# A change to a kernel

A Trainium2 kernel in Tile. Each change is traced through the code before it is run; then its result is given, and at the end why.

## The inputs

From the reference program:

~~~python
D_MODEL = 1024
BATCH = 1
SEQ = 512
DEPTH = 1
HEAD_DIM = 64
ROPE_THETA = 500000.0
ROT_DIM = HEAD_DIM // 4
Q_BLOCK = 128
NEG_INF = -1e30
DIFF_HEADS = 4
DIFF_QK_DIM = HEAD_DIM
DIFF_V_DIM = 2 * HEAD_DIM
MLA_HEADS = 8
MLA_Q_RANK = 384
MLA_KV_RANK = 256
MLA_NOPE_DIM = 64
MLA_ROPE_DIM = 32
MLA_V_DIM = 64
DIL_PATTERNS = ((128, 1), (512, 4), (2048, 16))
DIL_GROUPS = len(DIL_PATTERNS)
DIL_HEADS = 4
DIL_QK_DIM = HEAD_DIM
DIL_V_DIM = 2 * HEAD_DIM
BRANCH_A = DIFF_HEADS * DIFF_V_DIM
BRANCH_B = MLA_HEADS * MLA_V_DIM
BRANCH_C = DIL_HEADS * DIL_V_DIM
N_BRANCHES = 3
IN_SIZES = (DIFF_HEADS * 2 * DIFF_QK_DIM, DIFF_HEADS * 2 * DIFF_QK_DIM, DIFF_HEADS * DIFF_V_DIM,
            MLA_Q_RANK, MLA_KV_RANK, MLA_ROPE_DIM,
            DIL_GROUPS * DIL_HEADS * DIL_QK_DIM, DIL_GROUPS * DIL_HEADS * DIL_QK_DIM,
            DIL_GROUPS * DIL_HEADS * DIL_V_DIM,
            N_BRANCHES * D_MODEL)
IN_WIDTH = int(sum(IN_SIZES))
N_EXPERTS = 16
TOP_K = 2
~~~

The reference program's inputs, by name, type and shape:

~~~text
x: float32 [1, 512, 1024]
positions: int32 [1, 512]
ln_in_g: float32 [1024]
ln_in_b: float32 [1024]
w_in: float32 [1, 1024, 8352]
b_gate: float32 [1, 3072]
lam_q1: float32 [1, 64]
lam_k1: float32 [1, 64]
lam_q2: float32 [1, 64]
lam_k2: float32 [1, 64]
diff_norm_g: float32 [1, 128]
mla_q_norm_g: float32 [1, 384]
mla_kv_norm_g: float32 [1, 256]
w_mla_qb: float32 [1, 384, 768]
w_mla_kvb: float32 [1, 256, 1024]
w_branch_a: float32 [1, 512, 1024]
w_branch_b: float32 [1, 512, 1024]
w_branch_c: float32 [1, 512, 1024]
w_out: float32 [1, 1024, 1024]
ln1_g: float32 [1, 1024]
ln1_b: float32 [1, 1024]
router_w: float32 [1024, 16]
router_bias: float32 [16]
w_exp_gate: float32 [1, 16, 1024, 256]
w_exp_up: float32 [1, 16, 1024, 256]
w_exp_down: float32 [1, 16, 256, 1024]
w_sh_gate: float32 [1, 1024, 256]
w_sh_up: float32 [1, 1024, 256]
w_sh_down: float32 [1, 256, 1024]
ln2_g: float32 [1, 1024]
ln2_b: float32 [1, 1024]
~~~

## The kernel

This version passes the check below. Parts that the changes do not touch are left out, as marked.

~~~python
import math
from contextlib import ExitStack
import concourse.bass as bass
import concourse.tile as tile
from concourse import mybir
from concourse._compat import with_exitstack
import concourse._compat as _compat
def _warn_once_fixed(msg, *args, **kwargs):
    pass
_compat.warn_once_per_call_stack = _warn_once_fixed
_compat.log.warn_once_per_call_stack = _warn_once_fixed
try:
    import concourse.bass as _b
    _b.log.warn_once_per_call_stack = _warn_once_fixed
except Exception:
    pass
F32 = mybir.dt.float32
FR = mybir.dt.float32r
BF = mybir.dt.bfloat16
I32 = mybir.dt.int32
AF = mybir.ActivationFunctionType
OP = mybir.AluOpType
AX = mybir.AxisListType
PSUM = bass.MemoryType.PSUM
DRAM = bass.MemoryType.DRAM
D = 1024
S = 512
NT = 4
KB = 8
NE = 16
NL = 2
CAP = 128
ALPHA = 2.0 ** 0.25
LAM_INIT = 0.8 - 0.6 * math.exp(-0.0)
WCH = 2048
# ... lines 36 to 41 stand in the diff
        self.stop, self.dbg, self.cap = stop, dbg or {}, cap
        self.alt = 0
    def dump(self, name, ap):
        if name in self.dbg:
            self.nc.sync.dma_start(self.dbg[name], ap)
    def recip_sqrt(self, pool, v, eps, n):
        steps = self.recip_sqrt_steps(pool, v, eps, n)
        while True:
            try:
                next(steps)
            except StopIteration as r:
                return r.value
    def recip_sqrt_steps(self, pool, v, eps, n):
        nc = self.nc
        ve = pool.tile([128, n], F32, name="rs_v", bufs=4)
        y = pool.tile([128, n], F32, name="rs_y", bufs=4)
        t = pool.tile([128, n], F32, name="rs_t", bufs=4)
        nc.vector.tensor_scalar(ve, v, float(eps), None, op0=OP.add)
        nc.scalar.activation(y, ve, AF.Sqrt)
        yield
        nc.vector.reciprocal(y, y)
# ... lines 63 to 67 left out
        nc.vector.scalar_tensor_tensor(y, t, 1.5, y, op0=OP.add, op1=OP.mult)
# ... lines 69 to 75 left out
    def slot_tile(self, kind):
        n = self.wn[kind]
        self.wn[kind] = (n + 1) % sum(b[kind] for _, *b in self.wps)
        for pool, *b in self.wps:
# ... lines 80 to 82 left out
    def wpools(self, wlen, *pools):
        self.wlen, self.wps, self.wn = wlen, list(pools), [0, 0, 0]
    def wstart(self, src, n):
        raw = self.slot_tile(0)
        self.nc.sync.dma_start(raw[:, :n], src)
        return raw
    def wsplit(self, raw, n, steps=1):
        hi, lo = self.slot_tile(1), self.slot_tile(2)
        for i in range(0, n, n // steps):
            cs = slice(i, i + n // steps)
            self.split(hi[:, cs], lo[:, cs], raw[:, cs])
        return hi, lo
    def wload(self, src, n):
        return self.wsplit(self.wstart(src, n), n)
    def split(self, hi, lo, src):
        nc = self.nc
        nc.scalar.activation(hi, src, AF.Copy)
        nc.vector.tensor_sub(lo, src, hi.bitcast(F32))
    def evac(self, out, src):
        self.alt ^= 1
        if self.alt:
            self.nc.scalar.activation(out, src, AF.Copy)
        else:
            self.nc.vector.tensor_copy(out, src)
    def mm_bank(self):
        return self.ps.tile([128, 512], F32, name="mm", bufs=2)
    def tr_bank(self):
        return self.ps.tile([128, 512], F32, name="tr", bufs=2)
    def sc_bank(self):
        return self.ps.tile([128, 512], F32, name="sc", bufs=2)
    def pv_bank(self):
        return self.ps.tile([128, 512], F32, name="pv", bufs=1)
    def consts(self):
# ... lines 116 to 118 left out
        self.wp = self.wctx.enter_context(tc.tile_pool(name="w", bufs=2))
        self.wpools(1024, (self.wp, 2, 3, 3))
        self.ps = ctx.enter_context(tc.tile_pool(name="psum", bufs=1, space=PSUM))
        self.dp = ctx.enter_context(tc.tile_pool(name="dram", bufs=1, space=DRAM))
# ... lines 123 to 127 left out
        nc.gpsimd.iota(self.jp, pattern=[[1, 128]], base=0, channel_multiplier=-1)
# ... lines 129 to 132 left out
    def rope_tables(self):
        nc, cp = self.nc, self.cp
        W = 24
# ... lines 136 to 142 left out
        sh = [128, NT, W]
# ... lines 144 to 212 left out
        nc.vector.reduce_sum(sm, pr, axis=AX.X)
# ... lines 214 to 221 left out
    def ln_norm(self, pool, x, gb):
        nc = self.nc
        st = pool.tile([128, 2, 6], F32, name="ln_st", bufs=2)
        for i in range(2):
            nc.vector.bn_stats(st[:, i, :], x[:, i * 512:(i + 1) * 512])
        mv = pool.tile([128, 2], F32, name="ln_mv", bufs=2)
        nc.vector.bn_aggr(mv, st)
        rs = self.recip_sqrt(pool, mv[:, 1:2], 1e-5, 1)
        nm = pool.tile([128, 1], F32, name="ln_nm", bufs=2)
        nc.vector.scalar_tensor_tensor(nm, mv[:, 0:1], -1.0, rs, op0=OP.mult, op1=OP.mult)
        nc.scalar.activation(x, x, AF.Identity, scale=rs, bias=nm)
        nc.vector.tensor_mul(x, x, gb[:, 0])
        nc.gpsimd.tensor_add(x, x, gb[:, 1])
# ... lines 235 to 244 left out
    def ln_in(self):
        nc, tc, a = self.nc, self.tc, self.a
        self.xctx = ExitStack()
        xp = self.xctx.enter_context(tc.tile_pool(name="xnT", bufs=1, side="right", reuse_waits="tile"))
        self.xh = xp.tile([128, KB, S], FR, name="xh")
        self.xl = xp.tile([128, KB, S], FR, name="xl")
        self.octx = ExitStack()
        self.op = self.octx.enter_context(tc.tile_pool(name="outs", bufs=1, side="right", reuse_waits="tile"))
        self.xn_dram = self.dp.tile([NT, 128, D], F32, name="xn_dram")
        with tc.tile_pool(name="ln0", bufs=1) as lp:
            xs = []
# ... lines 256 to 260 left out
            gb = lp.tile([128, 2, D], F32, name="gb")
# ... lines 262 to 267 left out
    def proj(self, src, ncols, use):
        n = 4 * ncols
        W = [[t[:, :n].rearrange("p (k n) -> p k n", k=4) for t in self.wload(src[:, i * n:(i + 1) * n], n)]
# ... lines 271 to 280 left out
    def rope(self, q, nh, off, half, coff):
        g = self.nc.gpsimd
        sh = [128, NT, nh, half]
        cs = self.cos[:, :, None, coff:coff + half].to_broadcast(sh)
        sn = self.sin[:, :, None, coff:coff + half].to_broadcast(sh)
        x1 = q[:, :, :, off:off + half]
# ... lines 287 to 293 left out
        g.tensor_tensor(x1, t[0], t[1], op=OP.subtract)
# ... lines 295 to 298 left out
        return self.ap.tile([128, S], FR, name="T", bufs=16)
# ... lines 300 to 326 left out
        def use(c2, p):
            if n_u:
                self.evac(qf[:, 2 * c2:2 * c2 + 2, :w], p[:, :, :w])
            for i, V in enumerate(v_tiles):
                sl = slice(w + 128 * i, w + 128 * (i + 1))
                self.split(V[:, 0, 2 * c2:2 * c2 + 2, :], V[:, 1, 2 * c2:2 * c2 + 2, :], p[:, :, sl])
# ... lines 333 to 342 left out
        nc.scalar.activation(out, src, AF.Exp, bias=nmax, scale=scale, accum_out=sm)
# ... lines 344 to 386 left out
        for half in range(2):
# ... lines 388 to 420 left out
        nc.scalar.activation(sq, ms, AF.Ln, bias=self.eps6)
        nc.scalar.activation(sq, sq, AF.Exp, scale=-0.5)
# ... lines 423 to 432 left out
        def use(c2, p):
            cs = slice(2 * c2, 2 * c2 + 2)
            self.evac(t[:, cs], p[:, :, :t.shape[2]])
            if i == 1:
                self.evac(self.kr[:, cs], p[:, :, 128:160])
# ... lines 438 to 449 left out
        rs = self.recip_sqrt(self.ap, ss[:, 0:2].rearrange("p a b -> p (a b)"), 1e-6, 2 * NT)
# ... lines 451 to 453 left out
    def latent_T(self):
        nc = self.nc
        self.lat = []
        for b in range(5):
            src, o = ((self.cq, 0), (self.cq, 1), (self.cq2, 0), (self.ckv, 0), (self.ckv, 1))[b]
# ... lines 459 to 466 left out
    def b_proj(self, pr):
        nc = self.nc
        lat = self.lat
        src = self.a["w_mla"][pr]
# ... lines 471 to 492 left out
    def attn_b(self, pr, i, prj):
        nc = self.nc
        qf, kf, V = prj
        scale = 96 ** -0.5
        qk = []
        for src in (qf, kf):
# ... lines 499 to 506 left out
        for half in range(2):
            pth, ptl = self.pt_tiles()
            for l in range(2):
# ... lines 510 to 512 left out
                mx = self.small(1, "mx")
                nc.vector.reduce_max(mx, sc, axis=AX.X)
                nm = self.small(1, "nm")
# ... lines 516 to 532 left out
    def attn_c(self, h, q, k, Vs):
        nc = self.nc
        pv = self.pv_bank()
        for half in range(2):
            pth, ptl = self.pt_tiles()
            g0 = [t[:, :1024].rearrange("p (k n) -> p k n", k=NT) for t in (pth, ptl)]
            g12 = [t[:, 1024:].rearrange("p (g n) -> p g n", g=2) for t in (pth, ptl)]
            for l in range(2):
                c = 2 * half + l
                sl = slice(c * 128, (c + 1) * 128)
                s0 = self.sc_bank()
                for v in range(2):
                    nc.tensor.matmul(s0, q[0][v][:, sl], k[0][0], start=(v == 0), stop=(v == 1))
                s1 = self.sc_bank()
# ... lines 547 to 551 left out
                mx = self.small(2, "mx2")
# ... lines 553 to 558 left out
                nm = self.small(1, "nm")
# ... lines 560 to 569 left out
            hs = slice(half * 256, (half + 1) * 256)
# ... lines 571 to 587 left out
    def attention(self):
# ... lines 589 to 591 left out
        with tc.tile_pool(name="attn", bufs=1, reuse_waits="tile") as self.ap, \
                tc.tile_pool(name="qf", bufs=1, reuse_waits="tile") as self.qp:
# ... lines 594 to 602 left out
    def side_weights(self, src):
        raw = self.wp.tile([128, 1024], F32, name="graw", bufs=1)
# ... lines 605 to 608 left out
    def gm_bank(self):
        return self.ps.tile([128, 512], F32, name="gm", bufs=1)
# ... lines 611 to 618 left out
        nc.scalar.activation(t, p, AF.Tanh, scale=0.5, bias=self.hbg[:, n:n + 1])
# ... lines 620 to 623 left out
    def branch_out(self, e, k):
        raw = self.ap.tile([128, S], F32, name="gt", bufs=2)
# ... lines 626 to 629 left out
    def branch_mm(self, p, j, w, outs, ks):
        cs = slice(j % 2 * 128, (j % 2 + 1) * 128)
        w = [t[:, :1024].rearrange("p (k n) -> p k n", k=4) for t in w]
        for k in ks:
            self.mm3(p, w[0][:, k, cs], w[1][:, k, cs], *outs[k], k == 0, k == 3)
    def gated(self, p, t, u=None):
        self.nc.vector.scalar_tensor_tensor(t, t, 1.0, p, op0=OP.add, op1=OP.mult)
# ... lines 637 to 654 left out
    def last_branch(self):
# ... lines 656 to 660 left out
        def begin(j):
# ... lines 662 to 667 left out
            else:
                g[j] = [self.ap.tile([128, S], F32, name="gt", bufs=2) for _ in range(2)]
# ... lines 670 to 673 left out
        for j in range(3):
            begin(j)
        for j in range(8):
            self.branch_mm(p[j], j, w[j // 2], outs, range(3, 4))
            t, u = g[j]
            nc.vector.scalar_tensor_tensor(t, t, 1.0, p[j], op0=OP.add, op1=OP.mult)
            (nc.vector if j > 5 else nc.gpsimd).tensor_add(t, t, u)
            nc.scalar.activation(self.xh[:, j], t, AF.Copy, scale=0.5)
            nc.vector.scalar_tensor_tensor(self.xl[:, j], t, 0.5, self.xh[:, j].bitcast(F32), op0=OP.mult,
                                           op1=OP.subtract)
            if j + 3 < 8:
                begin(j + 3)
    def mix(self):
        nc, tc, a = self.nc, self.tc, self.a
        def pool(name, ctx=self.ctx, **kw):
            return ctx.enter_context(tc.tile_pool(name=name, bufs=1, reuse_waits="tile", **kw))
        self.lnp = pool("ln")
        self.xp = pool("xT")
        xp = pool("x1")
        self.x1 = [xp.tile([128, D], F32, name=f"x1{c}") for c in range(NT)]
# ... lines 694 to 700 stand in the diff
            raw = [self.wstart(a["w_out"][q], WCH) for q in range(4)]
        for c in range(NT):
# ... lines 703 to 708 stand in the diff
            p = self.mm_bank()
            sl = slice(c * 128, (c + 1) * 128)
            for kb in range(KB):
                self.mm3(p[:, :256], self.xh[:, kb, sl], self.xl[:, kb, sl], W[q][0][:, kb], W[q][1][:, kb], kb == 0,
# ... lines 713 to 749 stand in the diff
        nc.gpsimd.dma_start(rw, a["router_w"])
        self.rhl = rp.tile([128, KB, 32], FR, name="rhl")
        nc.vector.tensor_copy(self.rhl[:, :, 0:16], rw)
        nc.vector.tensor_sub(self.rhl[:, :, 16:32], rw, self.rhl[:, :, 0:16].bitcast(F32))
        self.rb = rp.tile([128, NE], F32, name="rb")
# ... lines 755 to 761 stand in the diff
        nc.vector.tensor_scalar(self.Lm, self.jp, 0.0, None, op0=OP.is_gt)
# ... lines 763 to 771 stand in the diff
        for c in range(NT):
            nc.vector.tensor_copy(self.tk[:, c, 0:1], pi)
# ... lines 774 to 785 stand in the diff
            nc.tensor.matmul(p[:, :16], xl[:, kb], self.rhl[:, kb, 0:16], start=False, stop=(kb == KB - 1))
# ... lines 787 to 904 stand in the diff
                                     self.rkm[:, :, e, None].to_broadcast([128, NT, 128]), op=OP.is_equal)
        return oh
    def gather_ix(self, oh):
        p = self.pv_bank()
        for c in range(NT):
            self.nc.tensor.matmul(p[:, :2], oh[:, c], self.tk[:, c], start=(c == 0), stop=(c == NT - 1))
        return p
    def gather_rows(self, p):
        nc = self.nc
        f = self.ep.tile([128, 1], F32, name="ixf", bufs=3)
        nc.vector.reduce_sum(f, p[:, :2], axis=AX.X)
        ix = self.ep.tile([128, 1], I32, name="ix", bufs=3)
        nc.vector.tensor_copy(ix, f)
        xg = self.ep.tile([128, D], F32, name="xg", bufs=3)
        nc.gpsimd.indirect_dma_start(out=xg, out_offset=None, in_=self.x1_dram,
                                     in_offset=bass.IndirectOffsetOnAxis(ap=ix[:, :1], axis=0))
        return xg
    def x_T(self, x, pool=None):
        xh, xl = [(pool or self.xp).tile([128, KB, 128], FR, name=n, bufs=2) for n in ("xgh", "xgl")]
        self.to_T(x, 0, xh, xl)
        return xh, xl
    def ffn_in(self, xh, xl, W):
        p = self.mm_bank()
        for kb in range(KB):
            w = [t.rearrange("p (k n) -> p k n", k=4) for t in W[kb // 4]]
            self.mm3(p, xh[:, kb], xl[:, kb], w[0][:, kb % 4], w[1][:, kb % 4], kb == 0, kb == KB - 1)
        return p
    def ffn_act(self, p):
        nc = self.nc
        h = self.xp.tile([128, 256], F32, name="h", bufs=2)
        nc.scalar.activation(h, p[:, :256], AF.Silu)
        nc.vector.tensor_mul(h, h, p[:, 256:])
        return h
    def ffn_hT(self, h):
        nc = self.nc
        t = self.tr_bank()
        for k in range(2):
            nc.tensor.transpose(t[:, k * 128:(k + 1) * 128], h[:, k * 128:(k + 1) * 128], self.idf)
        hh = self.xp.tile([128, 2, 128], FR, name="hh", bufs=3)
        hl = self.xp.tile([128, 2, 128], FR, name="hl", bufs=3)
        self.split(hh, hl, t[:, :256].rearrange("p (a b) -> p a b", a=2))
        return hh, hl
    def ffn_out(self, hT, w, use):
        w = [t.rearrange("p (k n) -> p k n", k=2) for t in w]
        for half in range(2):
            y = self.sc_bank()
            cs = slice(half * 512, (half + 1) * 512)
            for k in range(2):
                self.mm3(y, hT[0][:, k], hT[1][:, k], w[0][:, k, cs], w[1][:, k, cs], k == 0, k == 1)
            use(half, y)
    def ffn(self, xh, xl, W, use):
        self.ffn_out(self.ffn_hT(self.ffn_act(self.ffn_in(xh, xl, W))), W[2], use)
    def ffn_weights(self, src):
        return [self.wload(src[i], WCH) for i in range(3)]
    def overflow(self):
        nc, a = self.nc, self.a
        with self.tc.For_i(0, NE, 1) as e:
            g = self.ep.tile([128, NT], F32, name="over_g", bufs=1)
            nc.sync.dma_start(g, self.over_dram[bass.ds(e, 1)].rearrange("e p c -> p (e c)"))
            W = self.ffn_weights([a["w_exp"][bass.ds(e, 1), i].rearrange("e p n -> p (e n)") for i in range(3)])
            for c in range(NT):
                x = self.ep.tile([128, D], F32, name="xg", bufs=3)
                nc.sync.dma_start(x, self.x1_dram[c * 128:(c + 1) * 128])
                xh, xl = self.x_T(x)
                def use(half, y):
# ... lines 970 to 982 stand in the diff
                self.yl[e] = (t[:, :D], t[:, D:])
                def use(half, y):
                    cs = slice(half * 512, (half + 1) * 512)
                    self.split(self.yl[e][0][:, cs], self.yl[e][1][:, cs], y)
            else:
                ys = self.ep2.tile([128, D], F32, name="ys", bufs=2)
                def use(half, y):
                    nc.scalar.activation(ys[:, half * 512:(half + 1) * 512], y, AF.Copy)
# ... lines 991 to 1009 stand in the diff
                split(nxt, 0)
            if e + 3 < NE:
                oh = self.gather_oh(e + 3)
            if e == 1:
                self.pctx.close()
                self.ep2 = self.ctx.enter_context(self.tc.tile_pool(name="ex2", bufs=1, reuse_waits="tile"))
            late = e + 3 - NL if NE <= e + 3 < NE + NL else None
            if late is not None:
                oh = self.last_oh(late)
            h = self.ffn_act(p)
            if nxt:
                xT[nxt] = self.x_T(xg.pop(nxt))
            if e:
                out(e - 1)
            if nxt is None:
                rows = self.back()
            hT[e] = self.ffn_hT(h)
            if late is not None:
                self.last_T(late, oh)
            elif oh is not None:
                oh = self.gather_ix(oh)
            if nxt:
                split(nxt, 1)
            if oh is not None and late is None:
                xg[e + 3] = self.gather_rows(oh)
        self.combine(rows, range(2))
        out(NE - 1)
        self.combine(rows, range(2, NT))
        self.yt = {(0, half): self.to_tokens(0, half) for half in range(2)}
    def back(self):
        rows = []
        for c in range(NT):
            ys = self.slot_tile(0 if c < 3 else 1).bitcast(F32).rearrange("p (k n) -> p k n", k=2)
            for k in range(2):
                self.nc.gpsimd.indirect_dma_start(
                    out=ys[:, k], out_offset=None, in_=self.ys_dram,
                    in_offset=bass.IndirectOffsetOnAxis(ap=self.slot[k][:, c:c + 1], axis=0))
            rows.append(ys)
        return rows
    def combine(self, rows, tiles):
        nc = self.nc
        for c in tiles:
            x = self.x1[c]
            for k in range(2):
                y, w = rows[c][:, k], self.w[k][:, c:c + 1]
                if c == NT - 1:
                    nc.scalar.activation(y, y, AF.Copy, scale=w)
                    nc.gpsimd.tensor_add(x, x, y)
                else:
                    nc.vector.scalar_tensor_tensor(x, y, w, x, op0=OP.mult, op1=OP.add)
    def last_oh(self, e):
        nc = self.nc
        w = self.ep2.tile([128, NT, 128], F32, name="ohw", bufs=1)
        for c in range(NT):
            nc.vector.tensor_scalar(w[:, c], self.itf, self.rkm[:, c, e, None], self.wlast[:, e - NE + NL, c, None],
                                    op0=OP.is_equal, op1=OP.mult)
        return w
    def last_T(self, e, w):
# ... lines 1068 to 1070 left out
        self.ohT[e] = [self.ep2.tile([128, S], FR, name=f"oh{k}{e}") for k in "hl"]
        self.split(*self.ohT[e], p)
    def to_tokens(self, c, half):
        y = (self.mm_bank() if half else self.sc_bank()) if c else self.pv_bank() if half else self.gm_bank()
        ts, cs = slice(c * 128, (c + 1) * 128), slice(half * 512, (half + 1) * 512)
        for e in range(NE - NL, NE):
            oh, ys = self.ohT[e], self.yl[e]
            self.mm3(y, oh[0][:, ts], oh[1][:, ts], ys[0][:, cs], ys[1][:, cs], e == NE - NL, e == NE - 1)
        return y
    def ln2(self, gb):
        nc = self.nc
        out = self.a["out"].rearrange("(i c) d -> c i d", c=NT)
        chain, scale = {}, {}
        for c in range(NT + 1):
            small, big = chain.get(c - 1, iter(())), scale.get(c - 2, iter(()))
            if c < NT:
                st = self.lnp.tile([128, 2, 6], F32, name="ln_st", bufs=2)
                x = self.x1[c]
                chain[c] = self.ln_chain(x, st)
                scale[c] = self.ln_scale(x, gb, out[c], c == NT - 1)
            for half in range(2):
                if c < NT:
                    cs = slice(half * 512, (half + 1) * 512)
                    y = self.yt.pop((c, half), None)
                    nc.vector.tensor_add(x[:, cs], x[:, cs], self.to_tokens(c, half) if y is None else y)
                    self.step(small, 2)
                    nc.vector.bn_stats(st[:, half, :], x[:, cs])
# ... lines 1098 to 1104 left out
        self.step(scale[NT - 1], 99)
    def step(self, ops, n):
        for _ in range(n):
            next(ops, None)
    def ln_chain(self, x, st):
        nc = self.nc
        mv = self.lnp.tile([128, 2], F32, name="ln_mv", bufs=2)
        nc.vector.bn_aggr(mv, st)
        yield
        rs = yield from self.recip_sqrt_steps(self.lnp, mv[:, 1:2], 1e-5, 1)
        nm = self.lnp.tile([128, 1], F32, name="ln_nm", bufs=2)
        nc.vector.scalar_tensor_tensor(nm, mv[:, 0:1], -1.0, rs, op0=OP.mult, op1=OP.mult)
        for i in range(2):
            cs = slice(i * 512, (i + 1) * 512)
            nc.scalar.activation(x[:, cs], x[:, cs], AF.Identity, scale=rs, bias=nm)
    def ln_scale(self, x, gb, out, last):
        nc = self.nc
        for i in range(2):
            cs = slice(i * 512, (i + 1) * 512)
            nc.vector.tensor_mul(x[:, cs], x[:, cs], gb[:, 0, cs])
            (nc.vector if last else nc.gpsimd).tensor_add(x[:, cs], x[:, cs], gb[:, 1, cs])
            if last:
                nc.sync.dma_start(out[:, cs], x[:, cs])
            if i == 0:
                yield
        if not last:
# ... lines 1131 to 1143 stand in the diff
                              skip_runtime_bounds_check_because="a count of tokens")
        with tc.If(most > self.cap):
            self.overflow()
        with tc.manual_schedule():
            self.ln2(gb2)
@with_exitstack
def hybrid_encoder_kernel(ctx: ExitStack, tc: tile.TileContext, a, stop=None, dbg=None, cap=CAP):
    b = Body(ctx, tc, a, stop, dbg, cap)
    b.consts()
    with tc.tile_pool(name="t0", bufs=1) as b.t0:
        b.ln_in()
        b.vectors()
        b.rope_tables()
        b.masks()
    b.attention()
    b.mix()
    b.dump("x1", b.x1_dram)
    b.moe()
def layout(inp):
    import numpy as np
    i = {k: np.asarray(v) for k, v in inp.items()}
    r = {}
    r["x"] = i["x"].reshape(S, D)
# ... lines 1167 to 1169 left out
    r["ln_in"] = np.stack([i["ln_in_g"], i["ln_in_b"]]).reshape(1, 2 * D)
    w = i["w_in"][0].reshape(KB, 128, -1)
    def blk(*parts):
        b = np.concatenate([w[:, :, o:o + n] for o, n in parts], axis=2)
# ... lines 1174 to 1184 left out
    g0 = 5280
    r["w_gate"] = np.stack([blk((g0 + 128 * n, 128)) for n in range(24)])
# ... lines 1187 to 1192 left out
    r["w_mla"] = np.concatenate([qb.transpose(2, 1, 0, 3).reshape(4, 128, 576), kvb], axis=2)
    r["b_gate"] = i["b_gate"][0].reshape(24, 128).T
    r["diff_norm_g"] = i["diff_norm_g"][0].reshape(128, 1)
    r["mla_q_norm_g"] = i["mla_q_norm_g"][0].reshape(3, 128).T
    r["mla_kv_norm_g"] = i["mla_kv_norm_g"][0].reshape(2, 128).T
# ... lines 1198 to 1200 left out
    r["w_out"] = i["w_out"][0].reshape(KB, 128, 4, 256).transpose(2, 1, 0, 3).reshape(4, 128, 2048)
    r["ln1"] = np.stack([i["ln1_g"][0], i["ln1_b"][0]]).reshape(1, 2 * D)
    r["ln2"] = np.stack([i["ln2_g"][0], i["ln2_b"][0]]).reshape(1, 2 * D)
    r["router_w"] = i["router_w"].reshape(KB, 128, NE).transpose(1, 0, 2).reshape(128, KB * NE)
    r["router_bias"] = i["router_bias"].reshape(1, NE)
    def gated(g, u, d):
        n = g.shape[0]
        gu = np.concatenate([g, u], axis=2).reshape(n, 2, 4, 128, 512).transpose(0, 1, 3, 2, 4).reshape(n, 2, 128, WCH)
# ... lines 1209 to 1227 left out
~~~

## The check

Each version is built for the chip and then run in the instruction-level simulator with its race detector on. The run must end, and the outputs must be finite and agree with the reference within bounds. A version can fail by a data race, a semaphore race, a deadlock, NaN or inf, wrong values, a read of memory that it has not written, or a refusal by the build. The simulator fills memory that was never written with NaN and refuses most reads of bytes that still belong to an earlier tile. Tile gives a tile its slot at its first write; tiles of one tag take their slots in the order in which the code first writes them, while other ready work may be reordered; a deadlock over slots is found when the kernel is built.

## Change 1, to the kernel above

~~~diff
--- before.py
+++ after.py
@@ -36,6 +36,8 @@
 NEG = -1e30
 THETA = 500000.0
 PLAN = "P0 P1 S0 A0 P2 S2 A1 P3 P4 S3 A2 P5 S5 A3 L0 L1 L2 N T Q0 H0 H1 Q1 H2 H3 Q2 H4 H5 Q3 H6 H7 P6 P7 S6 P8 S7 P9 C0 P10 S9 P11 S10 P12 C1 P13 S12 P14 S13 P15 C2 P16 S15 P17 S16 C3"
+ORDER = ("P20 P30 P21 P31 a0 P22 g0 P32 a1 T0 g1 P23 R0 a2 T1 P33 b g2 w a3 R1 g3 T2 s0 G0 R2 q T3 R3 r f0 G1 h0 G2 k o0 "
+         "i0 o1 i1 o2 i2 f1 h1 G3 f2 D0 h2 l f3 D1 h3 s1 D2 D3")
 class Body:
     def __init__(self, ctx, tc, a, stop=None, dbg=None, cap=CAP):
         self.ctx, self.tc, self.nc, self.a = ctx, tc, tc.nc, a
@@ -694,7 +696,7 @@
         self.wp = pool("w2")
         self.wpools(WCH, (self.wp, 2, 5, 5))
         self.pctx = ExitStack()
-        xp2 = pool("xT2", self.pctx)
+        self.xp2 = pool("xT2", self.pctx)
         gctx = ExitStack()
         self.gb1 = pool("gb1", gctx, side="right").tile([128, 2, D], F32, name="gb1")
         with tc.manual_schedule():
@@ -703,6 +705,7 @@
             nc.gpsimd.dma_start(self.x1[c], self.xn_dram[c])
         nc.gpsimd.dma_start(self.gb1, a["ln1"].to_broadcast([128, 2 * D]))
         W = {}
+        self.st = [self.lnp.tile([128, 4, 6], F32, name=f"st{c}") for c in range(NT)]
         def part(q, c):
             if q not in W:
                 W[q] = [t.rearrange("p (k n) -> p k n", k=KB) for t in self.wsplit(raw[q], WCH, 1 if q else 4)]
@@ -713,37 +716,82 @@
                          kb == KB - 1)
             xs = self.x1[c][:, q * 256:(q + 1) * 256]
             nc.vector.scalar_tensor_tensor(xs, xs, ALPHA, p[:, :256], op0=OP.mult, op1=OP.add)
+            nc.vector.bn_stats(self.st[c][:, q], xs)
         for q in range(2):
             for c in range(NT):
                 part(q, c)
         self.moe_consts()
-        xT, hT = {}, {}
-        for c in range(NT):
-            part(2, c)
-            part(3, c)
-            xT[c] = self.ln1(c, self.xp if c < 2 else xp2)
+        with tc.manual_schedule():
+            self.region(part, gctx, pool)
+    def region(self, part, gctx, pool):
+        nc, a = self.nc, self.a
+        shw, xT, ps, hs, hT, oh, ix = [], {}, {}, {}, {}, {}, {}
+        self.xg, self.eraw, self.eW = {}, {}, {}
         raw = [self.wstart(a["w_sh"][k], WCH) for k in range(2)]
-        gctx.close()
-        self.xctx.close()
-        self.ep = pool("ex", side="right")
-        self.wps.append((self.ep, 3, 0, 0))
-        self.wn[0] = 2
+        shw += [self.wsplit(r, WCH) for r in raw]
         raw.append(self.wstart(a["w_sh"][2], WCH))
-        def shared():
-            w = [self.wsplit(r, WCH) for r in raw]
-            for c in range(NT + 1):
-                if c < NT:
-                    hT[c] = self.ffn_hT(self.ffn_act(self.ffn_in(*xT.pop(c), w)))
-                if c:
-                    x = self.x1[c - 1]
-                    def use(half, y):
-                        xs = x[:, half * 512:(half + 1) * 512]
-                        nc.vector.scalar_tensor_tensor(xs, xs, ALPHA, y, op0=OP.mult, op1=OP.add)
-                    self.ffn_out(hT.pop(c - 1), w[2], use)
-            self.pctx.close()
-            self.pctx = ExitStack()
-            self.wps.append((pool("pre", self.pctx), 2, 0, 0))
-        self.shared = shared
+        shw.append(self.wsplit(raw[2], WCH))
+        self.estart(0, range(2))
+        for tok in ORDER.split():
+            t, n = tok[0], int(tok[1:] or 0)
+            if t == "P":
+                part(n // 10, n % 10)
+            elif t == "a":
+                self.ln1_norm(n)
+            elif t == "g":
+                self.ln1_scale(n)
+            elif t == "T":
+                xT[n] = self.x_T(self.x1[n], self.xp if n < 2 else self.xp2)
+            elif t == "R":
+                nc.scalar.dma_start(self.x1_dram[n * 128:(n + 1) * 128], self.x1[n])
+                self.ln1_logits(n, *xT[n])
+            elif t == "b":
+                gctx.close()
+                self.xctx.close()
+                self.ep = pool("ex", side="right")
+                self.wps.insert(0, (self.ep, 3, 0, 0))
+                self.wn[0] = 0
+            elif t == "w":
+                self.estart(0, range(2, 3))
+                self.estart(1, range(2))
+            elif t == "s":
+                self.esplit(0, n)
+            elif t == "G":
+                ps[n] = self.ffn_in(*xT.pop(n), shw)
+                if n == NT - 1:
+                    self.pctx.close()
+                    self.pctx = ExitStack()
+                    self.wps.append((pool("pre", self.pctx), 2, 0, 0))
+                    self.estart(1, range(2, 3))
+                    self.estart(2, range(3))
+            elif t == "f":
+                hs[n] = self.ffn_act(ps.pop(n))
+            elif t == "h":
+                hT[n] = self.ffn_hT(hs.pop(n))
+            elif t == "D":
+                x = self.x1[n]
+                def use(half, y):
+                    xs = x[:, half * 512:(half + 1) * 512]
+                    nc.vector.scalar_tensor_tensor(xs, xs, ALPHA, y, op0=OP.mult, op1=OP.add)
+                self.ffn_out(hT.pop(n), shw[2], use)
+            elif t == "q":
+                self.route(range(3))
+            elif t == "r":
+                self.route(range(3, 4))
+            elif t == "k":
+                self.route_ranks()
+            elif t == "o":
+                oh[n] = self.gather_oh(n)
+            elif t == "i":
+                self.xg[n] = self.gather_rows(self.gather_ix(oh.pop(n)))
+            elif t == "l":
+                self.route_late()
+            else:
+                raise ValueError(tok)
+    def estart(self, e, ks):
+        self.eraw.setdefault(e, {}).update({k: self.wstart(self.a["w_exp"][e, k], WCH) for k in ks})
+    def esplit(self, e, k):
+        self.eW.setdefault(e, {})[k] = self.wsplit(self.eraw[e][k], WCH)
     def moe_consts(self):
         nc, a, rp = self.nc, self.a, self.lnp
         rw = rp.tile([128, KB, 16], F32, name="rw")
@@ -755,7 +803,7 @@
         nc.gpsimd.dma_start(self.rb, a["router_bias"].to_broadcast([128, NE]))
         self.lg = rp.tile([128, NT, NE], F32, name="lg")
         it = rp.tile([128, 128], I32, name="it")
-        nc.gpsimd.iota(it, pattern=[[1, 128]], base=0, channel_multiplier=0)
+        nc.gpsimd.iota(it, pattern=[[1, 128]], base=1, channel_multiplier=0)
         self.itf = rp.tile([128, 128], F32, name="itf")
         nc.gpsimd.tensor_copy(self.itf, it)
         self.Lm = rp.tile([128, 128], BF, name="Lm")
@@ -763,9 +811,9 @@
         self.on = rp.tile([128, 128], BF, name="on")
         nc.vector.memset(self.on, 1.0)
         self.pw = rp.tile([128, NE], F32, name="pw")
-        nc.vector.tensor_scalar(self.pw, self.itf[:, :NE], -1.0, float(NE), op0=OP.mult, op1=OP.add)
+        nc.vector.tensor_scalar(self.pw, self.itf[:, :NE], -1.0, NE + 1.0, op0=OP.mult, op1=OP.add)
         self.eb = rp.tile([128, NE], F32, name="eb")
-        nc.vector.tensor_scalar(self.eb, self.itf[:, :NE], float(CAP), None, op0=OP.mult)
+        nc.vector.tensor_scalar(self.eb, self.itf[:, :NE], float(CAP), -float(CAP), op0=OP.mult, op1=OP.add)
         self.tk = rp.tile([128, NT, 2], BF, name="tk")
         pi = rp.tile([128, 1], I32, name="pi")
         nc.gpsimd.iota(pi, pattern=[[0, 1]], base=0, channel_multiplier=1)
@@ -774,12 +822,24 @@
             nc.vector.memset(self.tk[:, c, 1:2], 128.0 * c)
         self.x1_dram = self.dp.tile([S, D], F32, name="x1_dram")
         self.ys_dram = self.dp.tile([(NE - NL) * CAP, D], F32, name="ys_dram")
-    def ln1(self, c, pool):
-        nc = self.nc
-        x = self.x1[c]
-        self.ln_norm(self.lnp, x, self.gb1)
-        nc.gpsimd.dma_start(self.x1_dram[c * 128:(c + 1) * 128], x)
-        xh, xl = self.x_T(x, pool)
+    def ln1_norm(self, c):
+        nc, x = self.nc, self.x1[c]
+        mv = self.lnp.tile([128, 2], F32, name="ln_mv", bufs=2)
+        nc.vector.bn_aggr(mv, self.st[c])
+        rs = self.recip_sqrt(self.lnp, mv[:, 1:2], 1e-5, 1)
+        nm = self.lnp.tile([128, 1], F32, name="ln_nm", bufs=2)
+        nc.vector.scalar_tensor_tensor(nm, mv[:, 0:1], -1.0, rs, op0=OP.mult, op1=OP.mult)
+        for i in range(2):
+            cs = slice(i * 512, (i + 1) * 512)
+            nc.scalar.activation(x[:, cs], x[:, cs], AF.Identity, scale=rs, bias=nm)
+    def ln1_scale(self, c):
+        nc, x, gb = self.nc, self.x1[c], self.gb1
+        for i in range(2):
+            cs = slice(i * 512, (i + 1) * 512)
+            nc.vector.tensor_mul(x[:, cs], x[:, cs], gb[:, 0, cs])
+            (nc.vector if c == NT - 1 else nc.gpsimd).tensor_add(x[:, cs], x[:, cs], gb[:, 1, cs])
+    def ln1_logits(self, c, xh, xl):
+        nc = self.nc
         p = self.pv_bank()
         for kb in range(KB):
             nc.tensor.matmul(p[:, :32], xh[:, kb], self.rhl[:, kb], start=(kb == 0), stop=False)
@@ -787,118 +847,124 @@
         t = self.lnp.tile([128, NE], F32, name="lgt", bufs=2)
         nc.vector.tensor_copy(t, p[:, 16:32])
         nc.vector.tensor_add(self.lg[:, c], p[:, 0:16], t)
-        return xh, xl
-    def route(self):
+    def route(self, tiles):
         nc, v = self.nc, self.nc.vector
-        rp = self.lnp
-        cnt = [0]
-        def R(*sh, dt=F32):
-            cnt[0] += 1
-            return rp.tile([128, *sh], dt, name=f"r{cnt[0]}")
-        s, b = R(NT, NE), R(NT, NE)
-        nc.scalar.activation(s, self.lg, AF.Exp, scale=-1.0)
+        n = len(tiles)
+        ts = slice(tiles[0], tiles[0] + n)
+        new = self.lnp.tile
+        def R(*sh):
+            self.cnt = getattr(self, "cnt", 0) + 1
+            return new([128, *sh], F32, name=f"r{self.cnt}")
+        if tiles[0] == 0:
+            for k in ("rs", "o1", "o2", "sel"):
+                setattr(self, k, new([128, NT, NE], BF if k == "sel" else F32, name="r_" + k))
+        s, o1, o2 = [t[:, ts] for t in (self.rs, self.o1, self.o2)]
+        b = R(n, NE)
+        nc.scalar.activation(s, self.lg[:, ts], AF.Exp, scale=-1.0)
         v.tensor_scalar(s, s, 1.0, None, op0=OP.add)
         v.reciprocal(s, s)
-        v.tensor_add(b, s, self.rb[:, None, :].to_broadcast([128, NT, NE]))
+        v.tensor_add(b, s, self.rb[:, None, :].to_broadcast([128, n, NE]))
         g = b.rearrange("p c (g k) -> p (c g) k", k=4)
-        P, Q, m1, n1, gs = R(16, 2), R(16, 2), R(16), R(16), R(16)
-        v.tensor_tensor(P, g[:, :, 0:4:2], g[:, :, 1:4:2], op=OP.max)
-        v.tensor_tensor(Q, g[:, :, 0:4:2], g[:, :, 1:4:2], op=OP.min)
-        v.tensor_tensor(m1, P[:, :, 0], P[:, :, 1], op=OP.max)
-        v.tensor_tensor(n1, P[:, :, 0], P[:, :, 1], op=OP.min)
-        v.tensor_tensor(gs, Q[:, :, 0], Q[:, :, 1], op=OP.max)
-        v.tensor_tensor(n1, n1, gs, op=OP.max)
-        v.tensor_add(gs, m1, n1)
-        def first_max(src, n):
-            m, o = R(NT), R(NT, n)
-            v.reduce_max(m, src, axis=AX.X)
-            v.tensor_tensor(o, src, m[:, :, None].to_broadcast([128, NT, n]), op=OP.is_equal)
-            v.tensor_tensor(o, o, self.pw[:, None, :n].to_broadcast([128, NT, n]), op=OP.mult)
-            v.reduce_max(m, o, axis=AX.X)
-            v.tensor_tensor(o, o, m[:, :, None].to_broadcast([128, NT, n]), op=OP.is_equal)
-            return o
-        gm = first_max(gs.rearrange("p (c g) -> p c g", c=NT), 4).rearrange("p c g -> p (c g)")
-        v.tensor_tensor(g, g, gm[:, :, None].to_broadcast([128, 16, 4]), op=OP.mult)
-        pen = R(16)
-        v.tensor_scalar(pen, gm, 1.0, 1e30, op0=OP.subtract, op1=OP.mult)
-        v.tensor_tensor(g, g, pen[:, :, None].to_broadcast([128, 16, 4]), op=OP.add)
-        o1 = first_max(b, NE)
-        t = R(NT, NE)
-        v.tensor_scalar(t, o1, -3e30, None, op0=OP.mult)
-        v.tensor_add(b, b, t)
-        o2 = first_max(b, NE)
-        sel, selb = R(NT, NE), R(NT, NE, dt=BF)
-        v.tensor_add(sel, o1, o2)
-        v.tensor_copy(selb, sel)
+        P = R(4 * n, 6)
+        v.tensor_add(P[:, :, 0:2], g[:, :, 0:2], g[:, :, 2:4])
+        v.tensor_add(P[:, :, 2:5], g[:, :, 0:3], g[:, :, 1:4])
+        v.tensor_add(P[:, :, 5], g[:, :, 0], g[:, :, 3])
+        gs, pen = R(n, 4), R(n, 4)
+        v.reduce_max(gs.rearrange("p c g -> p (c g)"), P, axis=AX.X)
+        def first_max(o, src, m, op=OP.is_equal, scale=None):
+            sh = list(src.shape)
+            w = self.pw[:, None, :sh[2]].to_broadcast(sh)
+            mx = R(n)
+            if n == 1:
+                v.reduce_max(mx, src, axis=AX.X)
+                v.scalar_tensor_tensor(o[:, 0], src[:, 0], mx, self.pw[:, :sh[2]], op0=OP.is_equal, op1=OP.mult)
+                v.reduce_max(mx, o, axis=AX.X)
+                v.tensor_scalar(o[:, 0], o[:, 0], mx, scale, op0=op, op1=OP.mult if scale else OP.bypass)
+                return
+            v.reduce_max(mx, src, axis=AX.X)
+            v.tensor_tensor(o, src, mx[:, :, None].to_broadcast(sh), op=OP.is_equal)
+            v.tensor_tensor(o, o, w, op=OP.mult)
+            v.reduce_max(mx, o, axis=AX.X)
+            v.tensor_tensor(o, o, mx[:, :, None].to_broadcast(sh), op=op)
+            if scale:
+                v.tensor_scalar(o, o, scale, None, op0=OP.mult)
+        first_max(pen, gs, None, OP.not_equal, -1e30)
+        v.tensor_tensor(g, g, pen.rearrange("p c g -> p (c g)")[:, :, None].to_broadcast([128, 4 * n, 4]), op=OP.add)
+        first_max(o1, b, None)
+        v.scalar_tensor_tensor(b, o1, -3e30, b, op0=OP.mult, op1=OP.add)
+        first_max(o2, b, None)
+        v.tensor_add(self.sel[:, ts], o1, o2)
+    def route_ranks(self):
+        nc, v, sel = self.nc, self.nc.vector, self.sel
         p = self.pv_bank()
         for c in range(NT):
             o = p[:, c * NE:(c + 1) * NE]
             for k in range(c):
-                nc.tensor.matmul(o, self.on, selb[:, k], start=(k == 0), stop=False)
-            nc.tensor.matmul(o, self.Lm, selb[:, c], start=(c == 0), stop=True)
+                nc.tensor.matmul(o, self.on, sel[:, k], start=(k == 0), stop=False)
+            nc.tensor.matmul(o, self.Lm, sel[:, c], start=(c == 0), stop=True)
         for k in range(NT):
-            nc.tensor.matmul(p[:, 64:64 + NE], self.on, selb[:, k], start=(k == 0), stop=(k == NT - 1))
-        rk = R(5, NE)
-        v.tensor_copy(rk.rearrange("p a b -> p (a b)"), p[:, :80])
-        self.count = rk[:, 4]
-        rk = rk[:, :NT]
-        self.rkm = R(NT, NE)
-        v.tensor_scalar(self.rkm, rk, 1.0, None, op0=OP.add)
-        v.tensor_mul(self.rkm, self.rkm, sel)
-        v.tensor_scalar(self.rkm, self.rkm, 1.0, None, op0=OP.subtract)
-        def late():
-            ok, se, u = R(NT, NE), R(NT, NE), R(NT, NE)
-            v.tensor_scalar(ok, rk, float(self.cap), None, op0=OP.is_lt)
-            far = R(NT, NE)
-            v.tensor_copy(far, ok)
-            v.memset(far[:, :, NE - NL:], 0.0)
-            v.tensor_add(se, rk, self.eb[:, None, :].to_broadcast([128, NT, NE]))
-            v.tensor_mul(se, se, far)
-            w = [R(NT), R(NT)]
-            self.slot = []
-            for k, o in enumerate((o1, o2)):
-                v.tensor_mul(u, o, s)
-                v.reduce_sum(w[k], u, axis=AX.X)
-                v.tensor_mul(u, o, se)
-                f, i = R(NT), R(NT, dt=I32)
-                v.reduce_sum(f, u, axis=AX.X)
-                v.tensor_copy(i, f)
-                self.slot.append(i)
-            tot = R(NT)
-            v.tensor_add(tot, w[0], w[1])
-            v.reciprocal(tot, tot)
-            self.w = []
-            self.wlast = R(NL, NT)
-            for k, o in enumerate((o1, o2)):
-                v.tensor_mul(w[k], w[k], tot)
-                l = self.wlast if k == 0 else R(NL, NT)
-                lt = l.rearrange("p e c -> p c e")
-                v.tensor_mul(lt, o[:, :, NE - NL:], ok[:, :, NE - NL:])
-                v.tensor_tensor(lt, lt, w[k][:, :, None].to_broadcast([128, NT, NL]), op=OP.mult)
-                if k:
-                    v.tensor_add(self.wlast, self.wlast, l)
-                v.tensor_mul(u, o, far)
-                f = R(NT)
-                v.reduce_sum(f, u, axis=AX.X)
-                v.tensor_mul(f, f, w[k])
-                self.w.append(f)
-            over = R(NE, NT)
-            v.tensor_scalar(ok, ok, -1.0, 1.0, op0=OP.mult, op1=OP.add)
-            ov = over.rearrange("p e c -> p c e")
-            for k, o in enumerate((o1, o2)):
-                v.tensor_mul(u, o, ok)
-                v.tensor_tensor(u, u, w[k][:, :, None].to_broadcast([128, NT, NE]), op=OP.mult)
-                if k == 0:
-                    v.tensor_copy(ov, u)
-                else:
-                    v.tensor_add(ov, ov, u)
-            self.over_dram = self.dp.tile([NE, 128, NT], F32, name="over_dram")
-            nc.gpsimd.dma_start(self.over_dram.rearrange("e p c -> p e c"), over)
-            m, mi = R(1), R(1, dt=I32)
-            v.reduce_max(m, self.count, axis=AX.X)
-            v.tensor_copy(mi, m)
-            self.most = mi
-        self.route_late = late
+            nc.tensor.matmul(p[:, 64:64 + NE], self.on, sel[:, k], start=(k == 0), stop=(k == NT - 1))
+        self.rkm = self.lnp.tile([128, NT, NE], F32, name="r_rkm")
+        v.scalar_tensor_tensor(self.rkm.rearrange("p a b -> p (a b)"), p[:, :64], 1.0,
+                               sel.rearrange("p a b -> p (a b)"), op0=OP.add, op1=OP.mult)
+        self.rk = self.lnp.tile([128, 5, NE], F32, name="r_rk")
+        nc.scalar.activation(self.rk.rearrange("p a b -> p (a b)"), p[:, :80], AF.Copy)
+    def route_late(self):
+        nc, v = self.nc, self.nc.vector
+        rk, s, o1, o2 = self.rk[:, :NT], self.rs, self.o1, self.o2
+        def R(*sh, dt=F32):
+            self.cnt += 1
+            return self.lnp.tile([128, *sh], dt, name=f"r{self.cnt}")
+        ok, se, u = R(NT, NE), R(NT, NE), R(NT, NE)
+        v.tensor_scalar(ok, rk, float(self.cap), None, op0=OP.is_lt)
+        far = R(NT, NE)
+        v.tensor_copy(far, ok)
+        v.memset(far[:, :, NE - NL:], 0.0)
+        v.tensor_add(se, rk, self.eb[:, None, :].to_broadcast([128, NT, NE]))
+        v.tensor_mul(se, se, far)
+        w = [R(NT), R(NT)]
+        self.slot = []
+        for k, o in enumerate((o1, o2)):
+            v.tensor_mul(u, o, s)
+            v.reduce_sum(w[k], u, axis=AX.X)
+            v.tensor_mul(u, o, se)
+            f, i = R(NT), R(NT, dt=I32)
+            v.reduce_sum(f, u, axis=AX.X)
+            v.tensor_copy(i, f)
+            self.slot.append(i)
+        tot = R(NT)
+        v.tensor_add(tot, w[0], w[1])
+        v.reciprocal(tot, tot)
+        self.w = []
+        self.wlast = R(NL, NT)
+        for k, o in enumerate((o1, o2)):
+            v.tensor_mul(w[k], w[k], tot)
+            l = self.wlast if k == 0 else R(NL, NT)
+            lt = l.rearrange("p e c -> p c e")
+            v.tensor_mul(lt, o[:, :, NE - NL:], ok[:, :, NE - NL:])
+            v.tensor_tensor(lt, lt, w[k][:, :, None].to_broadcast([128, NT, NL]), op=OP.mult)
+            if k:
+                v.tensor_add(self.wlast, self.wlast, l)
+            v.tensor_mul(u, o, far)
+            f = R(NT)
+            v.reduce_sum(f, u, axis=AX.X)
+            v.tensor_mul(f, f, w[k])
+            self.w.append(f)
+        over = R(NE, NT)
+        v.tensor_scalar(ok, ok, -1.0, 1.0, op0=OP.mult, op1=OP.add)
+        ov = over.rearrange("p e c -> p c e")
+        for k, o in enumerate((o1, o2)):
+            v.tensor_mul(u, o, ok)
+            v.tensor_tensor(u, u, w[k][:, :, None].to_broadcast([128, NT, NE]), op=OP.mult)
+            if k == 0:
+                v.tensor_copy(ov, u)
+            else:
+                v.tensor_add(ov, ov, u)
+        self.over_dram = self.dp.tile([NE, 128, NT], F32, name="over_dram")
+        nc.gpsimd.dma_start(self.over_dram.rearrange("e p c -> p e c"), over)
+        m, self.most = R(1), R(1, dt=I32)
+        v.reduce_max(m, self.rk[:, 4], axis=AX.X)
+        v.tensor_copy(self.most, m)
     def gather_oh(self, e):
         oh = self.ep.tile([128, NT, 128], BF, name="ohx", bufs=2)
         self.nc.vector.tensor_tensor(oh, self.itf[:, None, :].to_broadcast([128, NT, 128]),
@@ -970,13 +1036,11 @@
                     xs = self.x1[c][:, half * 512:(half + 1) * 512]
                     nc.vector.scalar_tensor_tensor(xs, y, g[:, c:c + 1], xs, op0=OP.mult, op1=OP.add)
                 self.ffn(xh, xl, W, use)
-    def experts(self, xg):
-        nc, a = self.nc, self.a
-        raw, W, xT, hT = {}, {}, {}, {}
-        def start(e):
-            raw[e] = [self.wstart(a["w_exp"][e, k], WCH) for k in range(3)]
-        def split(e, k):
-            W.setdefault(e, {})[k] = self.wsplit(raw[e][k], WCH)
+    def experts(self):
+        nc = self.nc
+        xg, W, split = self.xg, self.eW, self.esplit
+        xT, hT = {}, {}
+        self.yl, self.ohT = {}, {}
         def out(e):
             if e >= NE - NL:
                 t = self.slot_tile(2)
@@ -991,19 +1055,14 @@
             self.ffn_out(hT.pop(e), W[e][2], use)
             if e < NE - NL:
                 nc.gpsimd.dma_start(self.ys_dram[e * CAP:(e + 1) * CAP], ys)
-        start(0)
-        start(1)
-        self.wps.pop(2)
-        self.wn[0] %= sum(b[0] for _, *b in self.wps)
-        start(2)
-        split(0, 0)
-        split(0, 1)
+        self.wps.pop()
+        self.wn[0] = 0
         xT[0] = self.x_T(xg.pop(0))
         for e in range(NE):
             nxt = e + 1 if e + 1 < NE else None
             oh = None
             if e and e + 2 < NE:
-                start(e + 2)
+                self.estart(e + 2, range(3))
             p = self.ffn_in(*xT.pop(e), W[e])
             split(e, 2)
             if nxt:
@@ -1131,13 +1190,8 @@
             nc.sync.dma_start(out, x)
     def moe(self):
         nc, tc, a = self.nc, self.tc, self.a
-        self.route()
-        xg = {e: self.gather_rows(self.gather_ix(self.gather_oh(e))) for e in range(3)}
-        self.yl, self.ohT = {}, {}
-        self.shared()
-        self.route_late()
         with tc.manual_schedule():
-            self.experts(xg)
+            self.experts()
         gb2 = self.slot_tile(1).bitcast(F32).rearrange("p (k n) -> p k n", k=2)
         nc.sync.dma_start(gb2, a["ln2"].to_broadcast([128, 2 * D]))
         most = nc.values_load(self.most[0:1, 0:1], min_val=0, max_val=S,
~~~

### Trace

1. The hunks in diff order.
- The `ORDER` string is new.
- `self.xp2` replaces the local `xp2`.
- `self.st` gives four `[128, 4, 6]` tiles, and `part` gains a `bn_stats` per 256-column quarter.
- The loop of `part(2, c)` and `part(3, c)` leaves `mix`. `region` is called under `manual_schedule` and runs tokens over raw slots (kind 0), hi/lo slots (kinds 1 and 2), banks mm/tr/sc/pv, and pools `gb1`, `xnT`, `ex`, `xT2`, `pre`.
- `estart` and `esplit` are new.
- `it` starts at 1, and `pw` and `eb` are re-based.
- `ln1` becomes `ln1_norm`, `ln1_scale` and `ln1_logits`.
- `route` works on tile subsets, and `route_ranks` and `route_late` are new.
- `experts` takes its weights from `self.eW`, pops the last entry of `wps` and sets `wn[0] = 0`.
- `moe` loses the calls that moved.

2. Statistics. `part` writes `self.st[c][:, q]` for q = 0..3 after the in-place update of `xs`. `a0` follows P20 and P30, `a1` follows P31, `a2` follows P32 (and P23), `a3` follows P33. All four entries are therefore written before `bn_aggr`, and each covers 256 elements. This closes.

3. Re-based iota. `itf` is 1..128. `pw = -itf + 17` gives 16 - idx, as before. `eb = 128*itf - 128` gives 128*idx, as before. `rkm = (rank + 1) * sel` is 0 for an unselected expert, which matches no entry of `itf`, and rank + 1 otherwise. `gather_oh` and `last_oh` both compare against the same base. This closes.

4. Routing arithmetic. `P` holds pairs (0,2), (1,3), (0,1), (1,2), (2,3), (0,3), which are all six, so the maximum is the top-two sum. `pen` is `not_equal` times -1e30: zero on the first best group, -1e30 elsewhere. A value masked by -3e30 ranks below -1e30. For n = 1 the scalar `mx` is `[128, 1]`. `sel` in BF holds 0 or 1 exactly. The one PSUM input of the `rkm` instruction is `p[:, :64]`, and `sel` is in SBUF, so the limit of one PSUM tensor input stated by the Trainium skill's PSUM page is kept. This closes.

5. mm banks, two slots. G0 takes one and `f0` frees it. G1 takes the other, and G2 takes the first after `f0`. `f1` precedes G3. The hh/hl tiles have three slots: h0, h1 and h2 fill them, and D0 frees one before h3. This closes too.

6. Raw slots at the entry of `region`. `self.wpools(WCH, (self.wp, 2, 5, 5))` gives two raw buffers, and `ep` and `pre` are not attached yet. `mix` starts four loads: `raw = [self.wstart(a["w_out"][q], WCH) for q in range(4)]`. Call the buffers A and B. Loads q0 and q1 fill A and B. Load q2 needs q0's split, and q3 needs q1's. The splits sit in `part`, on first use: `if q not in W: W[q] = ... self.wsplit(raw[q], ...)`. The retained loop is `for q in range(2)`, so only q0 and q1 are split before `region`. At entry, A and B belong to w_out q2 and q3, both still unread.

7. First lines of `region`. `raw = [self.wstart(a["w_sh"][k], WCH) for k in range(2)]` asks for two more tiles of the raw kind. Tiles of one tag are first written in code order, so w_sh 0 and w_sh 1 come after q2 and q3 and each needs a buffer one of those gives up. A buffer is given up only after the last reader, which is the split inside P20 (q2) or P30 (q3).

8. Can those splits run first? The next line is `shw += [self.wsplit(r, WCH) for r in raw]`. It issues `nc.scalar.activation(hi, src, AF.Copy)` and `nc.vector.tensor_sub(...)` for w_sh 0 and 1, ahead of every token. P20 is the first token, and its split of q2 comes later on both ScalarE and VectorE. The Trainium skill's PSUM page states that the ScalarE and VectorE queues are strict FIFO. The chain is:
- the ScalarE copy for w_sh 0 waits for the DMA of w_sh 0;
- that DMA waits for q2 or q3 to release A or B;
- that release waits for the ScalarE copy of q2 or q3, queued behind the copy for w_sh 0.
This is a cycle.

9. Could reordering of ready work remove it? `region` is called inside `with tc.manual_schedule()`, whose purpose is to keep the written order. Even if the instructions could move, the hi tiles are first written in code order: hi of w_sh 0, hi of w_sh 1, hi of w_sh 2, then hi of q2. Writing hi of q2 ahead of hi of w_sh 0 breaks that order. The raw order closes the other side. The cycle does not rest on timing.

10. Is a load written ahead of its buffer's previous reader already harmful? No. In `mix`, load q2 is written before q0's split. That is harmless because q0's split is queued before any instruction needing q2. The difference in step 8 is that the consumer of the new load precedes the reader of the old one. The third load, `raw.append(self.wstart(a["w_sh"][2], WCH))` with its split, also comes before P20. The five hi/lo buffers do not matter, because the shortage is in the two raw buffers. Lines 80 to 82 of `slot_tile` are left out, but a count of two for kind 0 stands in the tuple.

11. Token `b`. `gctx.close()` ends the `gb1` pool, while `g2` and `g3` come later and read `self.gb1`. `ex` is then opened on the same side. This is a use after a close. How the builder treats it is not shown, so it stays a second possible fault.

12. `pre`. At `b`, `ep` is put first and `wn[0] = 0`. E0/2, E1/0 and E1/1 go to `ep`. At G3, E1/2 and E2/0 go to `wp`, and E2/1 and E2/2 go to `pre`. In `experts`, trip e = 1 closes `pctx` and opens `ex2`, then `out(0)` writes `ys` there. `split(2, 1)` comes after that, and `split(2, 2)` comes in trip 2. The loads in `pre` are thus read after the close. If `ys` overlies them and waits for them, there is another cycle. If it does not wait, they can be overwritten before they are read. Step 8 is met earlier.

13. Weighing. The arithmetic and the banks hold. Two uses after a pool close are doubtful. The fault met first and on every schedule is the cycle at the top of `region`: two raw buffers held by w_out 2 and 3, with the shared-weight splits ahead of the splits that would free them. The expected outcome is a deadlock over slots, found when the kernel is built.

Verdict before the run: it deadlocks (chance of passing: 4 in 100).

### Result

The version deadlocked.

~~~text
DeadlockException: Deadlock detected!
Tile w0_8149 (needed by I-8150, InstDMACopy from kernel.py::89) is waiting for a slot of tag 'w0' (without tag= or offset=, a tile's tag is its name) of pool 'w2' (bufs=2); all of that tag's slots are held by w0_7870, w0_7872.
If the tiles on a line above must be live at the same time, raise bufs= for their tag or give some of them another tag.
  line 1278, in kernel: with tile.TileContext(nc, schedule_with_timeline_sim=True) as tc:
~~~

## Trying a fix

Steps 6 to 8 found it: I-8150 is a w_sh load wanting `w0` of `w2` (bufs=2); w0_7870 and w0_7872 are likely w_out 2 and 3, whose splits follow. The shared splits must follow P20 and P30. Steps 11 and 12 name early closes, mended too.

~~~diff
--- before.py
+++ after.py
@@ -37,5 +37,5 @@
 THETA = 500000.0
 PLAN = "P0 P1 S0 A0 P2 S2 A1 P3 P4 S3 A2 P5 S5 A3 L0 L1 L2 N T Q0 H0 H1 Q1 H2 H3 Q2 H4 H5 Q3 H6 H7 P6 P7 S6 P8 S7 P9 C0 P10 S9 P11 S10 P12 C1 P13 S12 P14 S13 P15 C2 P16 S15 P17 S16 C3"
-ORDER = ("P20 P30 P21 P31 a0 P22 g0 P32 a1 T0 g1 P23 R0 a2 T1 P33 b g2 w a3 R1 g3 T2 s0 G0 R2 q T3 R3 r f0 G1 h0 G2 k o0 "
+ORDER = ("P20 P30 P21 e0 P31 e1 a0 P22 e2 g0 P32 a1 T0 g1 P23 R0 a2 T1 P33 g2 a3 R1 g3 b w T2 s0 G0 R2 q T3 R3 r f0 G1 h0 G2 k o0 "
          "i0 o1 i1 o2 i2 f1 h1 G3 f2 D0 h2 l f3 D1 h3 s1 D2 D3")
 class Body:
@@ -728,8 +728,5 @@
         shw, xT, ps, hs, hT, oh, ix = [], {}, {}, {}, {}, {}, {}
         self.xg, self.eraw, self.eW = {}, {}, {}
-        raw = [self.wstart(a["w_sh"][k], WCH) for k in range(2)]
-        shw += [self.wsplit(r, WCH) for r in raw]
-        raw.append(self.wstart(a["w_sh"][2], WCH))
-        shw.append(self.wsplit(raw[2], WCH))
+        raw = [self.wstart(a["w_sh"][k], WCH) for k in range(3)]
         self.estart(0, range(2))
         for tok in ORDER.split():
@@ -737,4 +734,6 @@
             if t == "P":
                 part(n // 10, n % 10)
+            elif t == "e":
+                shw.append(self.wsplit(raw[n], WCH))
             elif t == "a":
                 self.ln1_norm(n)
@@ -762,5 +761,5 @@
                     self.pctx.close()
                     self.pctx = ExitStack()
-                    self.wps.append((pool("pre", self.pctx), 2, 0, 0))
+                    self.wps.insert(1, (pool("pre", self.pctx), 2, 0, 0))
                     self.estart(1, range(2, 3))
                     self.estart(2, range(3))
@@ -1056,5 +1055,5 @@
             if e < NE - NL:
                 nc.gpsimd.dma_start(self.ys_dram[e * CAP:(e + 1) * CAP], ys)
-        self.wps.pop()
+        self.wps.pop(1)
         self.wn[0] = 0
         xT[0] = self.x_T(xg.pop(0))
~~~

Each shared split now follows the splits that free its raw buffer, and five hi/lo slots suffice because q0 and q1 are finished. `gb1` closes after g3. `pre` holds expert 1's third and expert 2's first load, both split before `ex2` opens, so `ys` waits on nothing later. Pool space and left-out lines such as those of `slot_tile` remain risks, as does a hidden numerical or ordering fault. Chance of passing: 77 in 100.

The patched version passed the check.

The run confirms that the deadlock is gone; the patched version was not run on a chip. The patch cures the fault for the check. "must follow P20 and P30" is too wide: the first needs P20's split alone. The patch also writes `b` and `w` after g3. The moves of `b` and `pre` were not tested alone, and the place of `pre` rests on left-out lines of `slot_tile`. The shared splits could also stay where they were, with the splits of `w_out` 2 and 3 written before them.

## Why change 1 failed

The deciding rule comes from the code's two raw buffers and its written order: where the last reader of a buffer and the consumer of the load that takes that buffer over are kept in written order, here by the ScalarE and VectorE queues and by the hi/lo tags, the last reader has to be written first. Before the change, `part(2, c)` and `part(3, c)` ran ahead of the `w_sh` loads, so the splits under `if q not in W:` had already been written.

On a chip. The build stops while the instructions are being ordered, so no program exists and nothing reaches a chip.

The trace in hindsight. The forecast was right, and steps 6 to 8 decided it. Step 5 says "h0, h1 and h2 fill them": `ORDER` puts D0 before h2, so at most two hh/hl pairs are live. Step 9 rests partly on a guess about what `manual_schedule` keeps, and step 10 on left-out lines of `slot_tile`; the message's bufs=2 settles the latter.

The patched version removes the doubts of steps 11 and 12 along with the cycle: `gctx.close()` comes after g3, and by the slot count both loads in `pre` are split before `ex2` is opened. Whether that of step 12 would have stopped the first version was not run.

To carry over. When work moves into a fixed token order, list which tiles still hold each slot of a tag at entry, and check that their last readers are written before those consumers of the next loads that share an in-order queue or an output tag with them. A split hidden behind a first-use test moves with its first call.
